# A change to a kernel

A Trainium2 kernel in raw Bass. Each change is traced through the code before it is run; then its result is given, and at the end why.

## The inputs

From the reference program:

~~~python
D_MODEL = 1024
BATCH = 1
SEQ = 256
DEPTH = 2
N_MIXERS = 3
D_PLE = 256
NORM_EPS = 1e-6
Q_BLOCK = 128
NEG_INF = -1e30
MLA_HEADS = 16
MLA_Q_RANK = 384
MLA_KV_RANK = 256
MLA_NOPE = 64
MLA_ROPE = 32
MLA_V = 64
ROPE_THETA = 10000.0
DIL_PATTERNS = ((128, 1), (512, 4), (2048, 16))
DIL_GROUPS = len(DIL_PATTERNS)
DIL_HEADS = 16
DIL_HEAD_DIM = 64
REL_BUCKETS = 32
REL_MAX_DIST = 2048
FOX_HEADS = 16
FOX_HEAD_DIM = 64
D_FF = -(-8 * D_MODEL // (3 * 256)) * 256
HEAD_DIM = 64
N_MIX_HEADS = D_MODEL // HEAD_DIM
CONV_WIDTH = D_MODEL // 4
CONV_GROUPS = CONV_WIDTH // HEAD_DIM
RET_HEADS = (N_MIX_HEADS - CONV_GROUPS) // 2
MOBA_HEADS = N_MIX_HEADS - CONV_GROUPS - RET_HEADS
RET_WIDTH = RET_HEADS * HEAD_DIM
MOBA_WIDTH = MOBA_HEADS * HEAD_DIM
IN_COLS = 4 * RET_WIDTH + 3 * MOBA_WIDTH + 3 * CONV_WIDTH
CONV_K = 3
RET_CHUNK = 128
MOBA_BLOCK = 256
MOBA_TOPK = 3
MOBA_Q_CHUNK = 16
REL_MAX_DIST_2 = 128
ROPE_BASE = 10000.0
DN_ALPHA = (2.0 * DEPTH) ** 0.25
def setup_inputs(seed=0):
    out = dict(first_inputs(seed))
    for name, value in second_inputs(seed + 1).items():
        if name != "x":
            out[name + "_2"] = value
    return out
def setup_inputs(seed=0):
    import zlib
    import numpy as np
    out = dict(_drawn_inputs(seed))
    spreads = {}
    factors = {'rel_bias_2': 4.709}
    for name, (base, spread) in spreads.items():
        noise = np.random.default_rng([zlib.crc32(name.encode()), seed]).standard_normal(out[name].shape)
        drawn = base * np.exp(spread * noise) if base else spread * noise
        out[name] = jnp.asarray(drawn.astype(out[name].dtype))
    for name, factor in factors.items():
        out[name] = (out[name] * factor).astype(out[name].dtype)
    return out
~~~

## The kernel

This version passes the check below. Parts that the changes do not touch are left out, as marked.

~~~python
from contextlib import ExitStack, contextmanager
import math
import numpy as np
import concourse.bass as bass
from concourse import mybir
F32 = mybir.dt.float32
F32R = mybir.dt.float32r
I32 = mybir.dt.int32
BF16 = mybir.dt.bfloat16
ALU = mybir.AluOpType
ACT = mybir.ActivationFunctionType
AX = mybir.AxisListType
P = 128
SEQ = 256
TB = SEQ // P
D = 1024
KT = D // P
D_FF = 2816
FT = D_FF // P
BANK = 512
# ... lines 21 to 29 left out
MLA_GROUP = 4
MLA_STEPS = 16 // MLA_GROUP
DIL = ((128, 1), (512, 4), (2048, 16))
NG = len(DIL)
PAIRS = 8
HD = 64
RH = 6
RW = RH * HD
BUCKETS = 32
CAUSAL_W = P + 2 * P
SPAN = 3 * P
# ... lines 41 to 45 left out
PROJ_N, FFN_OUT_N = KT // 2, FT // 2
TAIL1 = PROJ_N + FT + FFN_OUT_N + PROJ_N + 1
TAIL2 = PROJ_N + FT + FFN_OUT_N
MIX2_WIDTHS = (W,) * 9 + (3 * 384, 3 * 384, 2 * 384) + (W,) * 3
STAGES = (
# ... lines 51 to 53 left out
    ("w_dil", PAIRS, DIL_WIDTHS),
# ... lines 55 to 64 left out
C_MLA = 3
C_TAIL0 = C_MLA + MLA_STEPS * 3
C_DIL = C_TAIL0 + TAIL1
C_TAIL1 = C_DIL + PAIRS * 6
C_L2 = C_TAIL1 + TAIL1
C_L3 = C_L2 + len(MIX2_WIDTHS) + TAIL2
FIRST = (C_TAIL0, C_TAIL1, C_L2 + len(MIX2_WIDTHS), C_L3 + len(MIX2_WIDTHS))
C_WO = FIRST
C_IN = tuple(c + PROJ_N for c in FIRST)
C_OUT = tuple(c + FT for c in C_IN)
C_GATE = tuple(c + FFN_OUT_N for c in C_OUT[:2])
C_PROJ = tuple(c + PROJ_N for c in C_GATE)
# ... lines 77 to 85 left out
           T_PLE1: (2, 3, 4, 5), T_MIX3: (2, 3, 6, 7), T_MIX2: (0, 1, 2, 3),
           T_FFN2: (4, 5, 2, 3), T_FFN3: (4, 5, 2, 3),
           T_RET2: (6, 7), T_RET3: (6, 7)}
Y_AT = {("wo", 0): (3, 5), ("wo", 1): (0, 3), ("out", 0): (0, 6), ("out", 1): (0, 6), ("out", 2): (0, 4), ("out", 3): (0, 4)}
PAIRS_AT = ((4, 5), (6, 7), (2, 3))
ROWS_AT = {T_FFN0: ((3, 4, 7), (5, 6, 0)), T_DIL: ((4, 5), (6, 7)), T_FFN1: ((0, 1, 5), (4, 3, 0)),
           T_FFN2: ((0, 1, 6, 7), (4, 5, 0, 1)), T_FFN3: ((0, 1, 6, 7), (4, 5, 0, 1))}
TURNED_AT = {T_FFN0: (1, 2, 3), T_DIL: (0, 1), T_FFN1: (2, 3, 0), T_FFN2: (2, 3, 0, 1), T_FFN3: (2, 3, 0, 1)}
BEGUN = {t: len(at[0]) for t, at in ROWS_AT.items()}
BEGUN_BEFORE = {t: sum(BEGUN[u] for u in ROWS_AT if u < t) for t in ROWS_AT}
PAIRED = tuple(FT - BEGUN[t] for t in T_FFN)
FIRST_OF = {T_FFN0: C_IN[0], T_DIL: C_DIL, T_FFN1: C_IN[1], T_FFN2: C_IN[2], T_FFN3: C_IN[3]}
R_AT = {T_FFN0: 7, T_DIL: 5, T_FFN1: 1}
BIAS_AT = ((5, 0), (6, 0), (7, 0), (7, 32))
GAINED = (T_MLA, T_MLA_C, T_FFN0, T_DIL, T_FFN1)
YS = (("wo", 0), ("out", 0), ("proj", 0), ("wo", 1), ("out", 1), ("proj", 1), ("wo", 2), ("out", 2), ("wo", 3), ("out", 3))
def turn_at(t):
    return TURN_AT.get(t, (4, 5, 6, 7))
def turn_parts(t, tb):
    for k in range(TURN_HALVES[t]):
        b = tb * TURN_HALVES[t] + k
        yield b, turn_at(t)[b], range(4 * k, min(4 * k + 4, TURN_TILES[t]))
def y_at(name, l):
    return Y_AT.get((name, l), (0, 2))
def y_chunk(name, l):
    return {"wo": lambda: C_WO[l] + PROJ_N, "out": lambda: C_OUT[l] + FFN_OUT_N, "proj": lambda: C_PROJ[l] + 1}[name]() - 1
# ... lines 112 to 115 left out
def build(nc, x, pT, positions, inv_freq, gain_fm, gain_rows, onehot, rel_table, rel_table_2, causal, decay,
          ret_cos, ret_sin, ffn_conv, mix_conv, identity, weights, out):
    heads_all = NG * 16 + RH
# ... lines 119 to 121 left out
    with ctx:
        def sb(name, shape, dt=F32, at=ctx):
            return at.enter_context(nc.sbuf_tensor(name, shape, dt))
# ... lines 125 to 138 left out
        ident = sb("ident", [P, P])
# ... lines 140 to 143 left out
        rcos = sb("rcos", [P, TB, HD // 2])
        rsin = sb("rsin", [P, TB, HD // 2])
# ... lines 146 to 158 left out
        nmax = sb("nmax", [P, 2 * RH])
        rsum = sb("rsum", [P, 2 * RH])
        rinv = sb("rinv", [P, 2 * RH])
        rsum_q = sb("rsum_q", [P, 2, MLA_GROUP])
        rinv_q = sb("rinv_q", [P, 2, MLA_GROUP])
# ... lines 164 to 170 left out
        with ExitStack() as part:
            oneh = sb("oneh", [BUCKETS + 1, NG + 1, SPAN], F32, part)
            brow = sb("brow", [32 + RH, NG + 1, SPAN], F32, part)
# ... lines 174 to 180 left out
            qT = sb("qT", [MLA_HD, MLA_GROUP, SEQ], F32, part)
            kT = sb("kT", [MLA_HD, MLA_GROUP, SEQ], F32, part)
            prob0 = sb("prob0", [P, MLA_GROUP * CAUSAL_W], F32, part)
            probT0 = sb("probT0", [P, MLA_GROUP * 3, P], F32, part)
            over0 = sb("over0", [P, BANK], F32, part)
            table = sb("table", [BUCKETS + 1, heads_all], F32, part)
        with ExitStack() as part:
# ... lines 188 to 194 stand in the diff
        with ExitStack() as part:
            ret = sb("ret", [P, TB, 4 * RW], F32, part)
            rqk = sb("rqk", [P, RH, SEQ], F32, part)
            sc2 = sb("sc2", [P, RH, CAUSAL_W], F32, part)
            dec = sb("dec", [P, RH, CAUSAL_W], F32, part)
            mqk = sb("mqk", [P, RH // 2, 2, SEQ], F32, part)
            mvr = sb("mvr", [P, TB, RH, HD], F32, part)
# ... lines 202 to 208 left out
        psum = ctx.enter_context(nc.psum_tensor("psum", [P, 8, BANK], F32))
        flat = psum[:, :, :].rearrange("p b n -> p (b n)")
# ... lines 211 to 213 left out
        def y_rows(y, tb):
            return flat[:, y_at(*y)[tb] * BANK:y_at(*y)[tb] * BANK + D]
# ... lines 216 to 239 left out
        dbias_in = [sem("dbias0_in"), sem("dbias1_in")]
# ... lines 241 to 284 left out
        dqk_copied = sem("dqk_copied")
        d_copied = sem("d_copied")
        d_scored = sem("d_scored")
        d_maxed = sem("d_maxed")
        d_exped = sem("d_exped")
        d_inverted = sem("d_inverted")
        d_scaled = sem("d_scaled")
        d_turned = sem("d_turned")
        d_pt = sem("d_pt")
# ... lines 294 to 320 left out
        dve_step = sem("dve_step")
# ... lines 322 to 324 left out
        def _(sp):
            def load_x(tb):
                sp.dma_start(h[:, tb, :], x[tb * P:(tb + 1) * P, :]).then_inc(x_in[tb], 16)
            def stream(name, i, u, c):
# ... lines 329 to 332 left out
                src = weights[name][i, :, off:off + width]
                sp.dma_start(raw[:, c % SLOTS, 0:width], src).then_inc(landed[c % SLOTS], 16)
# ... lines 335 to 338 left out
            sp.dma_start(ident[:, :], identity).then_inc(ident_in, 16)
# ... lines 340 to 345 left out
            for dst, src in ((inv_f[:, :], inv_freq), (pos_i[:, :], positions), (mask[:, :], causal),
                             (fconv[:, :, :, :], ffn_conv), (mconv[:, :, :, :], mix_conv),
                             (rcos[:, :, :], ret_cos), (rsin[:, :, :], ret_sin)):
                sp.dma_start(dst, src).then_inc(const_in, 16)
# ... lines 350 to 352 left out
            sp.dma_start(table[0:BUCKETS, 0:NG * 16], rel_table).then_inc(bias_src_in, 16)
            sp.dma_start(table[0:BUCKETS, NG * 16:], rel_table_2).then_inc(bias_src_in, 16)
# ... lines 355 to 379 left out
        def _(pe):
            def mm(dst, lhsT, rhs, start, stop):
                return nc.tensor.matmul(dst, lhsT, rhs, start=start, stop=stop)
# ... lines 383 to 409 left out
            def begin(t, cs, cols, part):
                last = len(cs) - 1
# ... lines 412 to 470 left out
            def wide_chunk(c, m, n, lhs, at, down=False, second=lambda: None):
                hi, lo = chunk(c + m, D)
                for tb in range(TB):
                    if tb == 1:
                        second()
                    ins = wide_block(tb, m, hi, lo, n, lhs, at, down)
                ins.then_inc(chunk_used, 1)
            def wide_block(tb, m, hi, lo, n, lhs, at, down=False, midway=None):
                tok = slice(tb * P, (tb + 1) * P)
                dst = [psum[:, at[tb] + nb, :] for nb in range(2)]
                col = [slice(nb * BANK, (nb + 1) * BANK) for nb in range(2)]
# ... lines 482 to 513 left out
            def turn_tiles(t, tb, src, wait=False):
# ... lines 515 to 526 left out
            def ffn(l):
# ... lines 528 to 541 left out
                for m in range(FFN_OUT_N - HOLD):
                    pe.wait_ge(hidden_ready, l * FT + 2 * m + 2)
                    wide_chunk(C_OUT[l], m, FFN_OUT_N, (ht_hi, ht_lo), y_at("out", l),
                               second=(lambda: pe.wait_ge(hidden_ready, l * FT + FT - 2)) if m == 0 else lambda: None)
                pe.wait_ge(hidden_ready, l * FT + FT)
                wide_end(C_OUT[l], FFN_OUT_N, (ht_hi, ht_lo), y_at("out", l), (T_PLE0, T_PLE1, T_MIX3, None)[l], l >= 2)
            ot = (ot_hi, ot_lo)
            def wo(l, m):
                wide_chunk(C_WO[l], m, PROJ_N, ot, y_at("wo", l), l >= 2)
# ... lines 551 to 553 left out
            def ple(l, t, then):
# ... lines 555 to 561 left out
                wide_block(0, 3, *gate3, PROJ_N, xt, gate_at).then_inc(gate0_ready, 1)
                pe.wait_ge(p_ready, l + 1)
                proj = chunk(C_PROJ[l], D)
                wide_block(0, 0, *proj, 1, ot, proj_at).then_inc(y0_ready, 1)
                wide_block(1, 3, *gate3, PROJ_N, xt, gate_at).then_inc(chunk_used, 1)
                turn_block(then, 0)
                wide_block(1, 0, *proj, 1, ot, proj_at).then_inc(chunk_used, 1)
            def piece(k):
                return lambda kt: pe.wait_ge(piece_lo, 1 + max(p for p, (c, _, _, first) in enumerate(PIECES) if c == k and first <= kt))
# ... lines 571 to 590 left out
            def bias(g):
                n, (bank, at) = 16 if g < NG else RH, BIAS_AT[g]
                mm(psum[at:at + n, bank, 0:SPAN], table[:, 16 * g:16 * g + n], oneh[:, g, :], True, True).then_inc(bias_made, 1)
# ... lines 594 to 611 left out
            def mla_turn(step):
                pe.wait_ge(roped, step + 1)
                for n, qk in enumerate((q_rows, k_rows)):
                    if n == 1:
                        pe.wait_ge(heads_copied, step + 1)
                    for hh in range(MLA_GROUP):
                        for tb in range(TB):
                            bank, off = 3 + 2 * n + hh // 2, (hh % 2) * SEQ + tb * P
                            ins = nc.tensor.transpose(psum[0:MLA_HD, bank, off:off + P], qk[:, tb, hh, :], ident[:, :])
                ins.then_inc(qk_turned, 1)
            def mla_scores(step, first=False):
# ... lines 623 to 626 left out
                for hh in range(MLA_GROUP):
                    mm(psum[:, 0, hh * P:(hh + 1) * P], qT[:, hh, 0:P], kT[:, hh, 0:P], True, True)
                    ins = mm(flat[:, BANK + hh * SEQ:BANK + (hh + 1) * SEQ], qT[:, hh, P:SEQ], kT[:, hh, :], True, True)
                ins.then_inc(scored, 1)
            def spread(bank, off, qb, head0):
                for hh in range(2):
                    rows = slice(64 * hh, 64 * hh + 64)
                    inverse = rinv_q[:, qb, head0 + hh:head0 + hh + 1]
                    ins = mm(psum[rows, bank, off:off + P], inverse.to_broadcast([P, HD]), ident[:, :], True, True)
                return ins
            def mla_probs(step):
                pe.wait_ge(exped, 2 * step + 2)
                for j in range(3 * MLA_GROUP):
                    ins = nc.tensor.transpose(flat[:, j * P:(j + 1) * P], prob0[:, j * P:(j + 1) * P], ident[:, :])
                ins.then_inc(p_turned, 1)
            def mla_sum(step, bank_free):
                pe.wait_ge(pt_ready, step + 1)
                pe.wait_ge(sums_inverted, step + 1)
                for j in range(MLA_GROUP // 2):
                    for qb in range(2):
                        ins = spread(0, j * SEQ + qb * P, qb, 2 * j)
# ... lines 648 to 650 left out
                for hh in range(MLA_GROUP):
                    rows = slice(64 * (hh % 2), 64 * (hh % 2) + 64)
                    off = (hh // 2) * SEQ
                    far = MLA_GROUP + 2 * hh
                    mm(psum[rows, 7, off:off + P], v_rows[:, step % 2, 0, hh, :], probT0[:, hh, :], True, True)
                    mm(psum[rows, 7, off + P:off + SEQ], v_rows[:, step % 2, 0, hh, :], probT0[:, far, :], True, False)
                    ins = mm(psum[rows, 7, off + P:off + SEQ], v_rows[:, step % 2, 1, hh, :], probT0[:, far + 1, :], False, True)
# ... lines 658 to 660 left out
            bias(2)
            bias(3)
# ... lines 663 to 666 left out
            mla_sum(0, lambda: pe.wait_ge(brow_out, NG + 1))
# ... lines 668 to 673 left out
            last = MLA_STEPS - 1
            mla_scores(last)
            pe.wait_ge(ot_ready, 1)
            wo(0, 0)
# ... lines 678 to 680 left out
            mla_probs(last)
# ... lines 682 to 684 left out
            mla_sum(last, lambda: None)
            wo1(1).then_inc(chunk_used, 1)
            pe.wait_ge(ot_ready, last + 1)
            wo3 = wo_part(0, 3)
            wo3(0).then_inc(y0_ready, 1)
            wo2(1).then_inc(chunk_used, 1)
            wo3(1, lambda: turn_block(T_FFN0, 0)).then_inc(chunk_used, 1)
# ... lines 692 to 697 stand in the diff
                    pe.wait_ge(dqk_copied, NG * pair)
# ... lines 699 to 724 stand in the diff
                pe.wait_ge(d_copied, pair + 1)
                if pair > 0:
                    pe.wait_ge(d_ready, pair)
                pe.wait_ge(d_inverted, 2 * pair + 2)
                for qb in range(2):
                    spread(2, SEQ + qb * P, qb, 0)
                for g in range(NG):
                    for hh in range(2):
                        rows = slice(64 * hh, 64 * hh + 64)
                        mm(psum[rows, 2, 0:P], dv[:, par, 0, g, hh, :], probT1[:, hh, g, :], g == 0, g == NG - 1)
                for g in range(NG):
                    for kb in range(2):
                        for hh in range(2):
                            rows = slice(64 * hh, 64 * hh + 64)
                            ins = mm(psum[rows, 2, P:SEQ], dv[:, par, kb, g, hh, :], probT1[:, hh, NG + 2 * g + kb, :],
                                     g == 0 and kb == 0, g == NG - 1 and kb == 1)
# ... lines 741 to 757 stand in the diff
                d_values(n, 0)
# ... lines 759 to 779 stand in the diff
            wo2(1).then_inc(chunk_used, 1)
            wo3(1, lambda: turn_block(T_FFN1, 0)).then_inc(chunk_used, 1)
            ffn(1)
            ple(1, T_PLE1, T_MIX2)
            for l in (2, 3):
                n = l - 2
# ... lines 786 to 812 left out
                for f in range(RH):
                    for tb in range(TB):
                        off = 2 * BANK + f * SEQ + tb * P
                        ins = nc.tensor.transpose(flat[:, off:off + P], ret[:, tb, f * P:(f + 1) * P], ident[:, :])
# ... lines 817 to 821 left out
                for hh in range(RH):
                    rows = slice(64 * (hh % 2), 64 * (hh % 2) + 64)
                    q, k = mqk[rows, hh // 2, 0, :], mqk[rows, hh // 2, 1, :]
                    mm(logits[:, hh, near], q[:, 0:P], k[:, 0:P], True, True)
                    ins = mm(logits[:, hh, far], q[:, P:SEQ], k, True, True)
# ... lines 827 to 830 left out
                for hh in range(RH):
                    rows = slice(64 * (hh % 2), 64 * (hh % 2) + 64)
                    q, k = rqk[rows, hh // 2, :], rqk[rows, 3 + hh // 2, :]
                    mm(logits[:, hh, near], k[:, P:SEQ], q[:, P:SEQ], True, True)
                    ins = mm(logits[:, hh, far], k[:, 0:P], q, True, True)
# ... lines 836 to 838 left out
                for hh in range(RH):
                    o = slice(hh * HD, (hh + 1) * HD)
                    v = [ret[:, tb, 2 * RW + hh * HD:2 * RW + (hh + 1) * HD] for tb in range(TB)]
                    mm(psum[:, 2, o], dec[:, hh, far][:, 0:P], v[0], True, True)
                    mm(psum[:, 3, o], dec[:, hh, far][:, P:SEQ], v[0], True, False)
                    ins = mm(psum[:, 3, o], dec[:, hh, near], v[1], False, True)
                ins.then_inc(ret_summed, 1)
                pe.wait_ge(m_probs, n + 1)
                for j in range(3 * RH):
# ... lines 848 to 850 left out
                    ins = nc.tensor.transpose(flat[:, off:off + P], sc2[:, j // 3, (j % 3) * P:(j % 3 + 1) * P], ident[:, :])
# ... lines 852 to 855 left out
                for hh in range(RH):
                    rows = slice(64 * (hh % 2), 64 * (hh % 2) + 64)
# ... lines 858 to 867 left out
                wide_block(1, 0, *wo0, PROJ_N, ot, y_at("wo", l), True).then_inc(chunk_used, 1)
# ... lines 869 to 878 left out
        def _(act):
# ... lines 880 to 884 left out
            begun = [C_MLA]
            def ahead(c, lead=2):
# ... lines 887 to 889 left out
            def turn_hi_block(t, dst, tb):
                tok = slice(tb * P, (tb + 1) * P)
                for b, at, kts in turn_parts(t, tb):
                    act.wait_ge(turned, BANKS_BEFORE[t] + b + 1)
                    for n, kt in enumerate(kts):
                        src = psum[:, at, n * P:(n + 1) * P]
# ... lines 896 to 906 left out
            def y_squares(y, tb):
# ... lines 908 to 911 left out
                rows = y_rows(y, tb)
                for half in range(2):
                    squares(tb, rows[:, half * BANK:(half + 1) * BANK], 2 * tb + half, at=half * BANK).then_inc(squared, 1)
# ... lines 915 to 940 left out
            def ffn(l):
# ... lines 942 to 962 left out
                last = C_OUT[l] + FFN_OUT_N - 1
# ... lines 964 to 1056 left out
            def mla_exp(step):
                for qb in range(2):
                    act.wait_ge(maxed, 2 * step + qb + 1)
                    for hh in range(MLA_GROUP):
                        part = (slice(hh * P, (hh + 1) * P) if qb == 0
                                else slice(MLA_GROUP * P + hh * SEQ, MLA_GROUP * P + (hh + 1) * SEQ))
                        m = qb * MLA_GROUP + hh
                        ins = nc.scalar.activation(prob0[:, part], prob0[:, part], ACT.Exp, bias=nmax[:, m:m + 1],
                                                   accum_out=rsum_q[:, qb, hh:hh + 1])
                    ins.then_inc(exped, 1)
            def mla_pT(step):
                act.wait_ge(p_turned, step + 1)
                nc.scalar.activation(probT0[:, :, :].rearrange("p j q -> p (j q)"), flat[:, 0:3 * BANK],
# ... lines 1070 to 1078 left out
            ahead(C_MLA + 2)
            act.wait_ge(brow_out, NG + 1)
            for g in range(NG + 1):
                n = 16 if g < NG else RH
# ... lines 1083 to 1087 left out
            ahead(C_MLA + 5)
            mla_out(0)
            act.wait_ge(rows_stored, 16 * (NG + 1))
            toeplitz = bass.AP(tensor=bias_rows.tensor, offset=P - 1, ap=[[SPAN, heads_all], [-1, P], [1, 2 * P]])
            act.dma_start(bias_tiles, toeplitz).then_inc(tiles_stored, 16)
            for step in range(1, MLA_STEPS - 1):
# ... lines 1094 to 1096 left out
                ahead(C_MLA + 3 * step + 5)
                mla_out(step)
            last = MLA_STEPS - 1
            ahead(C_WO[0])
            mla_exp(last)
            ahead(C_WO[0] + 1)
            mla_pT(last)
            ahead(C_WO[0] + 1, LEAD)
            mla_out(last)
            ahead(C_WO[0] + 2, LEAD)
            border(T_FFN0, ("wo", 0), C_WO[0] + 3, True)
# ... lines 1108 to 1111 left out
            def load_dbias(pair, slot):
                of_head = bias_tiles[0:NG * 16, :, :].rearrange("(g r) q k -> r q g k", g=NG)
                for hh in range(2):
                    src = of_head[pair * 2 + hh]
                    act.dma_start(dbias[:, slot, hh, 0:3 * P].rearrange("p (g k) -> p g k", g=NG),
                                  src[:, :, P:]).then_inc(dbias_in[slot], 16)
                    act.dma_start(dbias[:, slot, hh, 3 * P:].rearrange("p (g k) -> p g k", g=NG),
                                  src).then_inc(dbias_in[slot], 16)
            def d_chunk(u, pair):
                ahead(C_DIL + 6 * pair + u)
            def d_copy(pair):
                par = pair % 2
                act.wait_ge(chunk_used, C_DIL + 6 * pair + 6)
                for tb in range(TB):
                    ins = nc.scalar.activation(dv[:, par, tb].rearrange("p g h d -> p (g h d)"), psum[:, 3 + tb, 0:3 * P],
                                               ACT.Copy, scale=rstd[:, tb:tb + 1])
                ins.then_inc(d_copied, 1)
# ... lines 1129 to 1135 stand in the diff
                nc.scalar.activation(probT1[:, hh].rearrange("p j q -> p (j q)"),
                                     flat[:, 5 * BANK:5 * BANK + 9 * P], ACT.Copy).then_inc(d_pt, 1)
            def d_out(pair):
                act.wait_ge(d_scaled, pair + 1)
                nc.scalar.activation(ot_hi[:, pair, :], psum[:, 2, 0:SEQ], ACT.Copy).then_inc(d_hi, 1)
            def d_step(pair):
# ... lines 1142 to 1156 stand in the diff
            load_dbias(0, 0)
            for u in range(6):
                d_chunk(u, 0)
            act.wait_ge(r_ready, 3)
            d_copy(0)
# ... lines 1162 to 1172 stand in the diff
            ahead(C_WO[1] + 2, LEAD)
            border(T_FFN1, ("wo", 1), C_WO[1] + 3, True)
            load_gain(4, 0)
            ffn(1)
            ple(1, T_MIX2)
            load_gain(5, 1)
            for l in (2, 3):
# ... lines 1180 to 1182 left out
                m_src = bias_tiles[NG * 16:, :, :].rearrange("h q k -> q h k")
# ... lines 1184 to 1186 left out
                for b in range(3):
                    ahead(c + 2 * b, LEAD - 1)
                    ahead(c + 2 * b + 1, LEAD - 1)
                    act.wait_ge(chunk_used, c + 2 * b + 2)
                    split = 3 * RW - 2 * BANK
                    for tb in range(TB):
                        src = psum[:, b % 2 + 2 * tb, :]
                        if b < 2:
                            ins = nc.scalar.activation(ret[:, tb, b * BANK:(b + 1) * BANK], src, ACT.Copy)
                        else:
                            nc.scalar.activation(ret[:, tb, 2 * BANK:3 * RW], src[:, 0:split], ACT.Copy)
                            ins = nc.scalar.activation(ret[:, tb, 3 * RW:], src[:, split:], ACT.Silu)
                    ins.then_inc(ret_copied, 1)
                for b in range(3):
                    ahead(c + 6 + b, LEAD - 1)
# ... lines 1202 to 1204 left out
                ahead(c + 9, LEAD - 1)
                act.wait_ge(ret_turned, n + 1)
                nc.scalar.activation(rqk[:, :, :].rearrange("p f t -> p (f t)"), flat[:, 2 * BANK:2 * BANK + RH * SEQ],
                                     ACT.Copy).then_inc(rqk_ready, 1)
                ahead(c + 10, LEAD - 1)
                ahead(c + 11, LEAD - 1)
# ... lines 1211 to 1214 left out
                ahead(c + 12, LEAD - 1)
                act.wait_ge(m_maxed, n + 1)
                for m in range(2 * RH):
                    part = sc2[:, m % RH, near if m < RH else far]
                    ins = nc.scalar.activation(part, part, ACT.Exp, bias=nmax[:, m:m + 1], accum_out=rsum[:, m:m + 1])
                ins.then_inc(m_exped, 1)
                ahead(c + 13, LEAD - 1)
# ... lines 1222 to 1225 left out
                nc.scalar.activation(probT2[:, 0:16, :].rearrange("p j q -> p (j q)"), flat[:, 4 * BANK:],
# ... lines 1227 to 1229 left out
                ahead(c + 14, LEAD)
# ... lines 1231 to 1233 left out
                nc.scalar.activation(ot_hi[:, 3:6, :].rearrange("p j t -> p (j t)"), flat[:, 4 * BANK:4 * BANK + 3 * SEQ],
                                     ACT.Copy).then_inc(m_hi, 1)
                ahead(C_WO[l], LEAD)
                for tb in range(TB):
                    turn_hi_block((T_RET2, T_RET3)[n], ot_hi, tb)
                for m in range(1, PROJ_N - 1):
                    ahead(C_WO[l] + m, LEAD)
                border(T_FFN[l], None, C_WO[l] + PROJ_N - 1, False)
                ffn(l)
        @block.vector
        def _(dve):
            v = nc.vector
            steps = [0, None, 0]
            def step(ins):
                steps[0] += 1
                ins.then_inc(dve_step, 1)
                dve.wait_ge(dve_step, steps[0] if steps[1] is None else steps[0] + steps[1] * steps[2])
# ... lines 1251 to 1303 left out
            def add_rms_y(y, slot, load, t):
                dve.wait_ge(g_in[slot], 16 * load)
                for tb in range(TB):
                    y_ready(y, tb)
                    rows = y_rows(y, tb)
# ... lines 1309 to 1320 left out
                    for half in range(2):
                        cols = slice(half * BANK, (half + 1) * BANK)
                        v.scalar_tensor_tensor(h[:, tb, cols], rows[:, cols], rstd[:, 2 + tb:3 + tb], h[:, tb, cols],
                                               ALU.mult, ALU.add).then_inc(rows_ready, 1)
# ... lines 1325 to 1348 left out
            def ffn(l):
                t = T_FFN[l]
                held = BEGUN[t]
                def tile(u, i):
# ... lines 1353 to 1366 left out
                    else:
# ... lines 1368 to 1372 left out
                        v.scalar_tensor_tensor(s[:, 2:], g[:, 0:SEQ - 2], cw[0], s[:, 2:], ALU.mult,
                                               ALU.add).then_inc(conv_ready, 1)
# ... lines 1375 to 1391 left out
            def ple(l, then):
                for tb in range(TB):
                    dve.wait_ge(sig_ready, TB * l + tb + 1)
                    y_ready(("proj", l), tb)
                    rows = flat[:, (4 + 2 * tb) * BANK:(6 + 2 * tb) * BANK]
                    for half in range(2):
                        cols = slice(half * BANK, (half + 1) * BANK)
                        step(v.tensor_tensor(rows[:, cols], rows[:, cols], t1[:, tb, cols], ALU.mult))
                        v.tensor_tensor(h[:, tb, cols], rows[:, cols], h[:, tb, cols], ALU.add).then_inc(rows_ready, 1)
                    turn_lo_block(then, xt_hi, xt_lo, tb)
            def layer_norm(y, load, t=None):
                for tb in range(TB):
                    y_ready(y, tb)
                    rows = y_rows(y, tb)
# ... lines 1406 to 1417 left out
                    for half in range(2):
                        cols = slice(half * BANK, (half + 1) * BANK)
                        v.scalar_tensor_tensor(h[:, tb, cols], rows[:, cols], rstd[:, tb:tb + 1], gbuf[:, 1, cols],
                                               ALU.mult, ALU.add).then_inc(rows_ready, 1)
# ... lines 1422 to 1454 left out
            v.tensor_scalar(ang[:, 1], size, -1.0, math.pi / 2, ALU.mult, ALU.add).then_inc(ang_ready, 1)
# ... lines 1456 to 1459 left out
            step(v.tensor_scalar(a, stat[:, 0:2 * TB], RMS_EPS, None, ALU.add))
            step(rsqrt_begin([(a, y, half, w)]))
            for n in range(3):
                step(v.tensor_tensor(w, y, y, ALU.mult))
                step(v.tensor_tensor(w, w, half, ALU.mult))
                ins = v.scalar_tensor_tensor(y, w, 1.5, y, ALU.add, ALU.mult)
# ... lines 1466 to 1481 left out
            def mla_kT(at):
                dve.wait_ge(qk_turned, at + 1)
                v.tensor_copy(kT[:, :, :].rearrange("p h t -> p (h t)"), flat[0:MLA_HD, 5 * BANK:7 * BANK]).then_inc(k_ready, 1)
            def mla_softmax(at):
                dve.wait_ge(scored, at + 1)
                parts = ((near4, psum[:, 0, :], mask[:, 0:P], P), (far4, flat[:, BANK:3 * BANK], mask[:, P:], SEQ))
                of = lambda tile, qb: tile[:, qb * MLA_GROUP:(qb + 1) * MLA_GROUP]
                for qb, (part, src, msk, k) in enumerate(parts):
                    step(v.scalar_tensor_tensor(by_head(prob0[:, part], k), by_head(src, k), MLA_HD ** -0.5,
                                                msk.unsqueeze(1).to_broadcast([P, MLA_GROUP, k]), ALU.mult, ALU.add))
                    v.tensor_reduce(of(nmax, qb), by_head(prob0[:, part], k), AX.X, ALU.max, negate=True).then_inc(maxed, 1)
                dve.wait_ge(exped, 2 * at + 2)
                v.reciprocal(rinv_q[:, :, :], rsum_q[:, :, :]).then_inc(sums_inverted, 1)
# ... lines 1495 to 1516 left out
            add_rms_y(("wo", 0), 0, 1, T_FFN0)
# ... lines 1518 to 1522 left out
            rms_r()
            r_rows(rb_dil, 2, T_DIL)
            def d_qk(u, par, pair, begun=False):
                if begun:
                    dve.wait_ge(rows_turned, BEGUN_BEFORE[T_DIL] + u + 1)
                else:
# ... lines 1529 to 1563 stand in the diff
            ffn(1)
            add_rms_y(("out", 1), 1, 2, T_PLE1)
            ple(1, T_MIX2)
            for l in (2, 3):
                n = l - 2
                c = C_MIX[l]
                for part in range(2):
                    dve.wait_ge(ret_copied, 3 * n + 1 + part)
                    qk = ret[:, :, part * RW:(part + 1) * RW].rearrange("p b (h d) -> p b h d", d=HD)
                    shape = [P, TB, RH, HD // 2]
                    size = TB * RH * HD // 2
                    tmp = [t1[:, :, :].rearrange("p b f -> p (b f)")[:, k * size:(k + 1) * size]
                           .rearrange("p (b h d) -> p b h d", b=TB, h=RH) for k in range(4)]
                    ins = rotate(qk[:, :, :, 0:HD // 2], qk[:, :, :, HD // 2:],
# ... lines 1578 to 1583 left out
                step(v.scalar_tensor_tensor(sc2[:, :, :], logits, HD ** -0.5, mbias[:, :, :], ALU.mult, ALU.add))
                v.tensor_reduce(nmax[:, 0:RH], sc2[:, :, near], AX.X, ALU.max, negate=True)
                v.tensor_reduce(nmax[:, RH:], sc2[:, :, far], AX.X, ALU.max, negate=True).then_inc(m_maxed, 1)
# ... lines 1587 to 1590 left out
                step(v.reciprocal(rinv[:, :], rsum[:, :]))
# ... lines 1592 to 1599 left out
                for k, op in ((2, None), (1, 1), (0, 2)):
                    for f in range(2):
                        if op is None:
                            ins = v.tensor_scalar(acc[:, f, :], prod[:, f, :], mconv[:, n, f, k:k + 1], None, ALU.mult)
                        else:
                            ins = v.scalar_tensor_tensor(acc[:, f, op:], prod[:, f, 0:SEQ - op], mconv[:, n, f, k:k + 1],
                                                         acc[:, f, op:], ALU.mult, ALU.add)
# ... lines 1607 to 1612 left out
                per_head = lambda a: a.rearrange("p b (h d) -> p b h d", d=HD)
                pairs = lambda s: s.rearrange("p (b h) -> p b h", b=TB)
                wide = lambda s: pairs(s).unsqueeze(3).to_broadcast([P, TB, RH, HD])
                step(v.tensor_reduce(pairs(mean12[:, :]), per_head(o_rows), AX.X, ALU.add))
                v.scalar_tensor_tensor(per_head(o_rows), wide(mean12[:, :]), -1.0 / HD, per_head(o_rows),
                                       ALU.mult, ALU.add).then_inc(ret_centered, 1)
                dve.wait_ge(ret_squared, n + 1)
                spread, w, root = [ret_stats[:, k, :] for k in range(3)]
                step(v.tensor_reduce(pairs(spread), per_head(sq), AX.X, ALU.add))
                step(v.tensor_scalar(spread, spread, 1.0 / HD, LN_EPS, ALU.mult, ALU.add))
                v.tensor_scalar(nhalf[:, :], spread, -0.5, None, ALU.mult)
                step(v.tensor_scalar(w.bitcast(I32), spread.bitcast(I32), 1, None, ALU.logical_shift_right))
                for y in (root, rstd[:, :]):
                    ins = v.tensor_scalar(y.bitcast(I32), w.bitcast(I32), -1, 0x5F3759DF, ALU.mult, ALU.add)
                step(ins)
                for _ in range(3):
                    step(v.tensor_tensor(w, root, rstd[:, :], ALU.mult))
                    step(v.tensor_tensor(w, w, nhalf[:, :], ALU.mult))
                    for y in (root, rstd[:, :]):
                        ins = v.scalar_tensor_tensor(y, w, 1.5, rstd[:, :], ALU.add, ALU.mult)
# ... lines 1633 to 1651 left out
def bucket_rows():
    d = (2 * P - 1 - np.arange(SPAN)).astype(np.int64)
    rows = np.zeros((BUCKETS + 1, NG + 1, SPAN), np.float32)
# ... lines 1655 to 1666 left out
        rows[bucket[valid], g, np.nonzero(valid)[0]] = 1.0
        rows[BUCKETS, g, ~valid] = NEG
    return rows
def constants():
# ... lines 1671 to 1679 left out
    rows = lambda t: np.ascontiguousarray(t.astype(np.float32).reshape(TB, P, HD // 2).transpose(1, 0, 2))
# ... lines 1681 to 1695 left out
def paired(w, n, left, right, step=P):
# ... lines 1697 to 1719 left out
        at = lambda g, kind: (3 * g + kind) * D + i * P
# ... lines 1721 to 1766 left out
~~~

## The check

Each version is built for the chip and then run in the instruction-level simulator with its race detector on. The run must end, and the outputs must be finite and agree with the reference within bounds. A version can fail by a data race, a semaphore race, a deadlock, NaN or inf, wrong values, a read of memory that it has not written, or a refusal by the build. The simulator fills memory that was never written with NaN and refuses most reads of bytes that still belong to an earlier tile.

## Change 1, to the kernel above

~~~diff
--- before.py
+++ after.py
@@ -188,7 +188,7 @@
             dqk = sb("dqk", [P, 2, NG, 2, SEQ], F32, part)
             dv = sb("dv", [P, 2, TB, NG, 2, HD], F32, part)
             dbias = sb("dbias", [P, 2, 2, 3 * NG * P], F32, part)
-            prob1 = sb("prob1", [P, 3 * NG * P], F32, part)
+            prob1 = sb("prob1", [P, 2, 3 * NG * P], F32, part)
             probT1 = sb("probT1", [P, 2, 3 * NG, P], F32, part)
             rb_dil = sb("rb_dil", [P, SEQ], F32, part)
             over1 = sb("over1", [P, SEQ], F32, part)
@@ -692,6 +692,8 @@
             ffn(0)
             ple(0, T_PLE0, T_DIL)
             def d_tiles(u, pair):
+                if u == 1:
+                    pe.wait_ge(d_maxed, 4 * pair - 1)
                 if u == 2:
                     pe.wait_ge(dqk_copied, NG * pair + 1)
                 else:
@@ -699,26 +701,35 @@
                 tiles_product(C_DIL + 6 * pair + u, u % 2)
             def d_values(n, pair):
                 if n == 0 and pair > 0:
-                    pe.wait_ge(d_copied, pair)
+                    pe.wait_ge(d_maxed, 4 * pair - 1)
                 kts = (range(0, 3), range(3, 6), range(6, 8))[n]
                 rows_product(C_DIL + 6 * pair + 3 + n, 3 * P, kts, xt, [psum[:, 3, 0:3 * P], psum[:, 4, 0:3 * P]],
                              n == 0, n == 2)
-            def d_scores(pair, par, hh):
-                if hh == 0:
-                    pe.wait_ge(dqk_copied, NG * (pair + 1))
-                else:
-                    pe.wait_ge(d_pt, 2 * pair + 1)
-                rows = slice(64 * hh, 64 * hh + 64)
+            def d_near(hh, g):
+                return psum[:, (5, 1)[hh], g * P:(g + 1) * P]
+            def d_far(hh, g):
+                at = (6, 3)[hh] * BANK + g * SEQ
+                return flat[:, at:at + SEQ]
+            def d_scores(pair, par):
+                pe.wait_ge(dqk_copied, NG * (pair + 1))
+                pe.wait_ge(d_copied, pair + 1)
+                if pair > 0:
+                    pe.wait_ge(d_pt, 2 * pair)
+                qk = [dqk[64 * hh:64 * hh + 64, par] for hh in range(2)]
                 for g in range(NG):
-                    q, k = dqk[rows, par, g, 0, :], dqk[rows, par, g, 1, :]
-                    mm(psum[:, 5, g * P:(g + 1) * P], q[:, 0:P], k[:, 0:P], True, True)
-                    ins = mm(flat[:, 6 * BANK + g * SEQ:6 * BANK + (g + 1) * SEQ], q[:, P:SEQ], k[:, :], True, True)
+                    for hh in range(2):
+                        mm(d_far(hh, g), qk[hh][:, g, 0, P:SEQ], qk[hh][:, g, 1, :], True, True)
+                for g in range(NG):
+                    for hh in range(2):
+                        ins = mm(d_near(hh, g), qk[hh][:, g, 0, 0:P], qk[hh][:, g, 1, 0:P], True, True)
                 ins.then_inc(d_scored, 1)
             def d_turn(pair, hh):
                 pe.wait_ge(d_exped, 4 * pair + 2 * hh + 2)
+                if hh == 1:
+                    pe.wait_ge(d_pt, 2 * pair + 1)
                 for j in range(3 * NG):
                     ins = nc.tensor.transpose(flat[:, 5 * BANK + j * P:5 * BANK + (j + 1) * P],
-                                              prob1[:, j * P:(j + 1) * P], ident[:, :])
+                                              prob1[:, hh, j * P:(j + 1) * P], ident[:, :])
                 ins.then_inc(d_turned, 1)
             def d_values_sum(pair, par):
                 pe.wait_ge(d_pt, 2 * pair + 2)
@@ -741,17 +752,15 @@
                 ins.then_inc(d_summed, 1)
             def d_step(pair):
                 par, nxt = pair % 2, pair + 1
-                d_scores(pair, par, 0)
+                d_scores(pair, par)
                 d_tiles(0, nxt)
+                d_tiles(1, nxt)
                 d_turn(pair, 0)
-                d_tiles(1, nxt)
-                d_scores(pair, par, 1)
                 d_tiles(2, nxt)
                 d_turn(pair, 1)
-                d_values(0, nxt)
+                for n in range(3):
+                    d_values(n, nxt)
                 d_values_sum(pair, par)
-                d_values(1, nxt)
-                d_values(2, nxt)
             begin_tiles(T_DIL, C_DIL, lambda: turn_r(3, T_DIL))
             d_tiles(2, 0)
             for n in range(3):
@@ -759,21 +768,19 @@
             for pair in range(PAIRS - 1):
                 d_step(pair)
             last = PAIRS - 1
-            d_scores(last, 1, 0)
+            d_scores(last, 1)
             pe.wait_ge(d_ready, 2)
-            pe.wait_ge(d_copied, PAIRS)
-            wo(1, 0)
+            wide_chunk(C_WO[1], 0, PROJ_N, ot, y_at("wo", 1), second=lambda: pe.wait_ge(d_maxed, 4 * PAIRS))
             d_turn(last, 0)
             pe.wait_ge(d_ready, 4)
             wo1 = wo_part(1, 1)
             wo1(0)
-            d_scores(last, 1, 1)
+            d_turn(last, 1)
             pe.wait_ge(d_ready, 6)
             wo2 = wo_part(1, 2)
             wo2(0)
-            d_turn(last, 1)
+            d_values_sum(last, 1)
             wo1(1).then_inc(chunk_used, 1)
-            d_values_sum(last, 1)
             pe.wait_ge(d_ready, PAIRS)
             wo3 = wo_part(1, 3)
             wo3(0).then_inc(y0_ready, 1)
@@ -1129,7 +1136,8 @@
             def d_exp(pair, hh):
                 for qb, part in enumerate((slice(0, 3 * P), slice(3 * P, 9 * P))):
                     act.wait_ge(d_maxed, 4 * pair + 2 * hh + qb + 1)
-                    nc.scalar.activation(prob1[:, part], prob1[:, part], ACT.Exp, bias=nmax[:, qb:qb + 1],
+                    col = 2 * hh + qb
+                    nc.scalar.activation(prob1[:, hh, part], prob1[:, hh, part], ACT.Exp, bias=nmax[:, col:col + 1],
                                          accum_out=rsum_q[:, qb, hh:hh + 1]).then_inc(d_exped, 1)
             def d_pcopy(pair, hh):
                 act.wait_ge(d_turned, 2 * pair + hh + 1)
@@ -1142,15 +1150,16 @@
                 nxt = pair + 1
                 load_dbias(nxt, nxt % 2)
                 d_chunk(0, nxt)
+                if pair > 0:
+                    d_out(pair - 1)
                 d_exp(pair, 0)
                 d_chunk(1, nxt)
+                d_exp(pair, 1)
+                d_chunk(2, nxt)
                 d_pcopy(pair, 0)
-                d_chunk(2, nxt)
-                d_exp(pair, 1)
                 d_chunk(3, nxt)
                 d_pcopy(pair, 1)
                 d_chunk(4, nxt)
-                d_out(pair)
                 d_chunk(5, nxt)
                 d_copy(nxt)
             act.wait_ge(tiles_stored, 16)
@@ -1162,11 +1171,12 @@
             for pair in range(PAIRS - 1):
                 d_step(pair)
             last = PAIRS - 1
+            d_out(last - 1)
             d_exp(last, 0)
             ahead(C_WO[1])
+            d_exp(last, 1)
             d_pcopy(last, 0)
             ahead(C_WO[1] + 1)
-            d_exp(last, 1)
             d_pcopy(last, 1)
             ahead(C_WO[1] + 1, LEAD)
             d_out(last)
@@ -1529,35 +1539,47 @@
                     dve.wait_ge(chunk_used, C_DIL + 6 * pair + u + 1)
                 v.tensor_tensor(dqk[:, par, u], psum[:, u % 2, :].rearrange("p (a t) -> p a t", a=2),
                                 rb_dil[:, :].unsqueeze(1).to_broadcast([P, 2, SEQ]), ALU.mult).then_inc(dqk_copied, 1)
-            def d_step(pair, par, loads, ahead=True):
-                dve.wait_ge(dbias_in[par], 16 * 4 * loads)
-                for hh in range(2):
-                    bias = dbias[:, par, hh, :]
-                    dve.wait_ge(d_scored, 2 * pair + hh + 1)
-                    parts = ((slice(0, 3 * P), psum[:, 5, 0:3 * P]),
-                             (slice(3 * P, 9 * P), flat[:, 6 * BANK:6 * BANK + 6 * P]))
-                    for qb, (part, src) in enumerate(parts):
-                        step(v.scalar_tensor_tensor(prob1[:, part], src, HD ** -0.5, bias[:, part], ALU.mult, ALU.add))
-                        v.tensor_reduce(nmax[:, qb:qb + 1], prob1[:, part], AX.X, ALU.max, negate=True).then_inc(d_maxed, 1)
-                    dve.wait_ge(d_exped, 4 * pair + 2 * hh + 2)
-                    v.reciprocal(rinv_q[:, :, hh:hh + 1], rsum_q[:, :, hh:hh + 1]).then_inc(d_inverted, 1)
-                    if ahead:
-                        for u in ((0, 1), (2,))[hh]:
-                            d_qk(u, 1 - par, pair + 1)
+            def d_scale(pair):
                 dve.wait_ge(d_summed, pair + 1)
                 step(v.tensor_copy(over1[:, :], psum[:, 2, SEQ:2 * SEQ]))
                 v.tensor_tensor(psum[:, 2, 0:SEQ], psum[:, 2, 0:SEQ], over1[:, :], ALU.mult).then_inc(d_scaled, 1)
+            def d_lo(pair):
                 dve.wait_ge(d_hi, pair + 1)
                 sl = bass.ds(pair, 1)
                 v.tensor_tensor(ot_lo[:, sl, :].rearrange("p j t -> p (j t)"), psum[:, 2, 0:SEQ],
                                 ot_hi[:, sl, :].rearrange("p j t -> p (j t)").bitcast(F32), ALU.subtract).then_inc(d_ready, 1)
+            def d_step(pair, par, loads, begun=True, ahead=True):
+                dve.wait_ge(dbias_in[par], 16 * 4 * loads)
+                if begun:
+                    d_scale(pair - 1)
+                dve.wait_ge(d_scored, pair + 1)
+                for hh in range(2):
+                    bias = dbias[:, par, hh, :]
+                    near_at, far_at = (5, 1)[hh] * BANK, (6, 3)[hh] * BANK
+                    parts = ((slice(0, 3 * P), flat[:, near_at:near_at + 3 * P]),
+                             (slice(3 * P, 9 * P), flat[:, far_at:far_at + 6 * P]))
+                    for qb, (part, src) in enumerate(parts):
+                        col = 2 * hh + qb
+                        out = prob1[:, hh, part]
+                        step(v.scalar_tensor_tensor(out, src, HD ** -0.5, bias[:, part], ALU.mult, ALU.add))
+                        v.tensor_reduce(nmax[:, col:col + 1], out, AX.X, ALU.max, negate=True).then_inc(d_maxed, 1)
+                    if hh == 0 and begun:
+                        d_lo(pair - 1)
+                for hh in range(2):
+                    dve.wait_ge(d_exped, 4 * pair + 2 * hh + 2)
+                    v.reciprocal(rinv_q[:, :, hh:hh + 1], rsum_q[:, :, hh:hh + 1]).then_inc(d_inverted, 1)
+                if ahead:
+                    for u in range(NG):
+                        d_qk(u, 1 - par, pair + 1)
             for u in range(NG):
                 d_qk(u, 0, 0, u < BEGUN[T_DIL])
-            d_step(0, 0, 1)
+            d_step(0, 0, 1, False)
             with loop(PAIRS // 2 - 1, 2 * (2 * 2 + 1)) as i:
                 for u in range(2):
                     d_step(1 + u + 2 * i, 1 - u, 1 + u + i)
-            d_step(PAIRS - 1, 1, PAIRS // 2, False)
+            d_step(PAIRS - 1, 1, PAIRS // 2, ahead=False)
+            d_scale(PAIRS - 1)
+            d_lo(PAIRS - 1)
             add_rms_y(("wo", 1), 0, 2, T_FFN1)
             rms_r()
             r_rows(rb_ffn, 3, T_FFN1)
~~~

### Trace

1. The diff in order.
 - `prob1` becomes `[P, 2, 1152]`: one half per `hh`, 4608 bytes more per partition.
 - `d_tiles`: u = 1 adds a wait on `d_maxed` 4·pair−1.
 - `d_values`: the wait on `d_copied` becomes `d_maxed` 4·pair−1 (banks 3, 4).
 - `d_scores`: both heads at once. hh 0 uses near bank 5 and far banks 6–7; hh 1 uses near bank 1 and far banks 3–4. `d_scored` now counts one per pair.
 - `d_turn`: `d_pt` wait for hh = 1; reads `prob1[:, hh]`; writes banks 5–7.
 - PE `d_step`: scores, tiles 0, tiles 1, turn 0, tiles 2, turn 1, values 0–2, sum.
 - PE tail: `wo(1, 0)` becomes a `wide_chunk` with a `second` wait on `d_maxed` 32; turns and sum move.
 - ACT: `nmax` column 2·hh+qb, reordered `d_step`, `d_out` deferred one pair, tail reordered.
 - DVE: `d_scale` and `d_lo` split out and deferred; both heads' maxima come before the reciprocals.

2. Sizes and indices. `nmax` has 2·RH = 12 columns and 0–3 are used. Far scores at `6*BANK + g*256` put g = 0, 1 in bank 6 and g = 2 in bank 7; those at `3*BANK + g*256` put them in banks 3 and 4. No product crosses a bank. The SBUF total cannot be formed from the printed lines.

3. Row tiles. hh 0 reads partitions 0–63 and hh 1 reads 64–127, so interleaved products run on different row tiles. The Trainium skill (PSUM page) warns that two row tiles must not write one bank at once. Far pairs are banks 6/3, 6/3, 7/4 and near pairs are 5/1, so no bank is shared. Closed.

4. Entry to `d_scores(pair)`. Bank 1 last held the u = 1 tile; `dqk_copied` ≥ 3(pair+1) says DVE has read it. Banks 3, 4 held the values; `d_copied` ≥ pair+1 covers them. Banks 5–7 held the transposes; `d_pt` ≥ 2·pair covers them. At pair 0 the values are 3, 1 and no `d_pt` wait; at pair 3 they are 12, 4, 6. Closed for these buffers' in-loop uses.

5. Reuse of bank 1 inside the loop. `d_tiles(1, nxt)` waits `d_maxed` ≥ 4·nxt−1 = 4·pair+3. DVE counts hh 0 near, hh 0 far, hh 1 near, hh 1 far as 4·pair+1 to +4. Count +3 comes after the stepped read of bank 1. Closed exactly.

6. Is `d_values(0, nxt)` short by one? Its wait is 4·pair+3, while banks 3, 4 are read for count 4·pair+4. However, `d_turn(pair, 1)` precedes it on PE and waits `d_exped` ≥ 4·pair+4. ACT raises that only after `act.wait_ge(d_maxed, 4 * pair + 2 * hh + qb + 1)` = 4·pair+4. The order holds through ACT.

7. `d_turn(pair, 0)` writes banks 5–7 after `d_exped` 4·pair+2, hence after both hh 0 reads. `d_turn(pair, 1)` waits `d_pt` 2·pair+1, after ACT copied the first set. `prob1` halves are rewritten only after `d_scored` of the next pair, which PE issues behind both turns and after `d_pt` 2·pair. Closed.

8. Bank 2. PE sum(pair) waits `d_ready` ≥ pair, which `d_lo(pair-1)` raises, and `d_inverted` 2·pair+2. DVE `d_scale(pair-1)` waits `d_summed` ≥ pair. `rinv_q` is rewritten after that wait, so PE has finished reading it. Closed.

9. Cycles at pair 3. ACT: `d_out(2)` needs `d_scaled` 3, which needs sum(2), earlier on PE than scores(3). DVE: `d_lo(2)` needs `d_hi` 3, given by that `d_out`. PE tiles 1 needs maxed 15, which needs only scores and `d_lo(2)`. PE tiles 2 needs `dqk_copied` 13, after DVE's reciprocals and `d_exp(3, 1)`, which ACT issues before chunk 2. The body of `ahead` is left out; no cycle appears in the printed waits.

10. DVE steps per middle `d_step`: four score steps plus one copy in `d_scale`, 5, so two pairs make 10 = `2 * (2 * 2 + 1)`. The first call, with `begun` False, makes four outside the loop. `loads` for pairs 1, 2, 3 are 1, 2, 2 with slots 1, 0, 1. Closed.

11. Reload of `dbias`. `load_dbias(nxt)` overwrites the slot used by pair−1. ACT has passed `d_exp(pair-1, 1)`, so `d_maxed` 4·pair was met and DVE's reads are over. Closed.

12. The PE tail. `d_scores(last, 1)` writes hh 1's near scores through `psum[:, (5, 1)[hh], ...]`, bank 1 columns 0–383, and far scores to banks 3, 4. Next come `pe.wait_ge(d_ready, 2)` and `wide_chunk(C_WO[1], 0, PROJ_N, ot, y_at("wo", 1), second=...)`. `Y_AT` gives `("wo", 1): (0, 3)`. In `wide_block`, `dst = [psum[:, at[tb] + nb, :] for nb in range(2)]`: tb 0 writes banks 0 and 1; tb 1 writes banks 3 and 4.

13. Does any wait protect bank 1 here? `second` runs only under `if tb == 1:`, so `d_maxed` ≥ 32 protects banks 3 and 4 alone. DVE reads bank 1 before count 31. `d_ready` ≥ 2 was met by `d_lo(1)`, five pairs earlier. The `dqk_copied` 24 and `d_copied` 8 waits precede the scores themselves. In-loop bank 1 had the count-3 wait of step 5; the tail has no counterpart.

14. Could the weight chunk supply the order? ACT's `ahead(C_WO[1])` follows only `d_exp(last, 0)`, which needs `d_maxed` 30, and `d_exp(last, 1)` comes after it. Even if chunk C_WO[1] were made only there, count 31 would not be implied. The bodies of `chunk` and `wide_block` are partly left out, but `midway` is None and the helper is shared by all layers; no printed line has a `d_maxed` wait on this path.

15. Timing. After the last scores, DVE works through hh 0's near and far parts, two reduces and `d_lo(6)` before touching bank 1. PE meanwhile can fill banks 0 and 1 at once. Thus the start of tb 0's group overwrites unread scores, and a same-bank collision is also possible. Wrong values would follow, but the unordered write and read is met first.

16. Rest of the tail: `d_turn(last, 1)` waits `d_exped` 32 and `d_pt` 15; the sum uses bank 2; `d_scale` and `d_lo` for pair 7 give `d_ready` 8. Nothing further.

17. Weighing: loop ordering holds, with the apparent short count in `d_values` closed through `d_exped`. The tail's first output-projection block writes bank 1 with no order against DVE's read of pair 7's hh 1 near scores. The forecast is a data race on PSUM bank 1.

Verdict before the run: it fails with a data race (chance of passing: 5 in 100).

### Result

The version failed with a data race.

~~~text
PsumBankConflict: PSUM bank conflict (core 0): DVE READ(psum) and the earlier PE WRITE(psum) both use PSUM bank 1, partitions 0-31, and nothing orders them: the earlier instruction is PE instruction #3746 and engine DVE is only synchronized with PE instructions through #3734.
Prior Instruction I-5228 :  PE Matmult out=[dt.float32@psum_set+512:[[4096, 128], [1, 512]]] in=[dt.float32r@w_hi_set+7680:[[12288, 128], [1, 512]], dt.float32r@ot_lo_set+256:[[2048, 128], [1, 128]]] start_tensor_calc=False stop_tensor_calc=False tile_size=(128, 128) tile_position=(0, 0) 
Current Instruction I-12761 : DVE TensorScalarPtr out=[dt.float32@prob1_set+1152:[[2304, 128], [1, 384]]] in=[dt.float32@psum_set+512:[[4096, 128], [1, 384]], 0.125, dt.float32@dbias_set+3456:[[4608, 128], [1, 384]]] op0=AluOpType.mult reverse0=False op1=AluOpType.add reverse1=False apply_transpose=False is_tensor_scalar_addr=False is_scalar_tensor_tensor=True is_tensor_tensor_scan=False negate_second_output=False  update:S[dve_step]++1
~~~

## Trying a fix

Steps 12 and 13 found this fault. PE #3746, reading `w_hi_set` and `ot_lo_set`, is the tail block's matmul into bank 1; the DVE instruction reads 384 scores there, adding `dbias` into `prob1_set+1152`. A wait for `d_maxed` 31 before that block is missing.

~~~diff
--- before.py
+++ after.py
@@ -771,4 +771,5 @@
             d_scores(last, 1)
             pe.wait_ge(d_ready, 2)
+            pe.wait_ge(d_maxed, 4 * PAIRS - 1)
             wide_chunk(C_WO[1], 0, PROJ_N, ot, y_at("wo", 1), second=lambda: pe.wait_ge(d_maxed, 4 * PAIRS))
             d_turn(last, 0)
~~~

Count 31 follows the stepped read of bank 1, so the first block is ordered; `second` still guards banks 3 and 4 with 32. DVE reaches 31 through `d_scored`, `d_summed` 7 and `d_hi` 7, none needing later PE work, so no deadlock is expected. Count 32 follows 31 on DVE. No space is added. The remaining risk is a second fault that the race hid, in left-out helpers or a loop step; the traced loop orderings make it unlikely. Chance of passing: 88 in 100.

The patched version passed the check.

The run confirms that the added wait closes the reported pair and that no second fault or deadlock showed; it was simulated, not run on a chip. The patch cures the fault by ordering alone. The wait stands before the whole block, so tb 0's bank 0 products, which no score touches, now wait for count 31 too.

## Why change 1 failed

The PSUM page of the Trainium skill gives the rule: accesses by two engines to one bank and quadrant must be ordered. Before the change, scores lay in banks 5 to 7, which this block never writes, and `dqk_copied` covered bank 1's last tile. A chip is exposed too: a late read gets projection sums as scores, and an overlapping one raises `PSUM_COLLISION` (not run).

The trace in hindsight. The forecast of the trace was right, and steps 12 and 13 decided it. Step 9 is loose: maxed 15 "needs only scores and `d_lo(2)`"; DVE first also waits `dbias_in` and runs `d_scale(2)`, which closes no cycle. Step 14 says `ahead(C_WO[1])` "follows only `d_exp(last, 0)`"; `d_out(last - 1)` precedes both, and together they still imply `d_maxed` 30 at most. Steps 9 and 14 rested partly on the left-out bodies of `ahead`, `chunk` and `wide_block`. The failing run settles step 14's doubt: no hidden wait orders this pair. Step 15's timing is not shown in detail by the message, which reports missing order, but it does name the PE write as the earlier of the two instructions. The patched version's pass agrees with the loop orderings of steps 4 to 11, which it left as they were.

To carry over. When a change moves scores into PSUM banks that a later output block also uses, check the tail after the loop separately: the first write to each bank must be ordered after that bank's last reader, by a wait of its own or by an order that earlier waits already give. A wait placed between the block's halves does not order the first half.
